# A change to a kernel

A Trainium2 kernel in raw Bass. Each change is traced through the code before it is run; then its result is given, and at the end why.

## The inputs

From the reference program:

~~~python
D_MODEL = 1024
BATCH = 1
SEQ = 1024
DEPTH = 1
D_SSM = 512
SSM_GROUP = 16
N_SSM_GROUPS = D_SSM // SSM_GROUP
SSM_STATE = 64
D_ATTN = D_MODEL - D_SSM
HEAD_DIM = 64
N_Q_HEADS = D_ATTN // HEAD_DIM
N_KV_HEADS = 2
Q_PER_KV = N_Q_HEADS // N_KV_HEADS
KV_DIM = N_KV_HEADS * HEAD_DIM
D_IN = D_SSM + D_ATTN + 2 * KV_DIM
WINDOW = 128
BLOCK = 128
N_BUCKETS = 32
MAX_DISTANCE = 128
D_FF = 2816
CONV_WIDTH = 3
N_MOD = 6
EPS = 1e-6
NEG_INF = -1e30
GRID_W = 64
CTX_LEN = 256
HG_DK = 128
HG_WIDTH = D_MODEL // 2
HG_HEADS = HG_WIDTH // HG_DK
HG_CHUNK = 64
SC_WIDTH = D_MODEL // 4
SC_TAPS = 3
SG_WIDTH = D_MODEL // 4
SG_HEADS = 4
SG_HEAD_DIM = SG_WIDTH // SG_HEADS
SG_CHUNK = 128
MIX_WIDTH = HG_WIDTH + SC_WIDTH + SG_WIDTH
HG_STATE_COLS = 3 * HG_WIDTH
IN_COLS = 5 * HG_WIDTH + 3 * SC_WIDTH + 2 * SG_WIDTH
ALPHA = (2 * DEPTH) ** 0.25
BETA = (8 * DEPTH) ** -0.25
TINY = 1e-30
O_Q = 3 * HG_WIDTH
O_G = 4 * HG_WIDTH
O_SC = 5 * HG_WIDTH
O_SG = O_SC + 3 * SC_WIDTH
def setup_inputs(seed=0):
    out = dict(first_inputs(seed))
    for name, value in second_inputs(seed + 1).items():
        if name != "x":
            out[name + "_2"] = value
    return out
def setup_inputs(seed=0):
    import zlib
    import numpy as np
    out = dict(_drawn_inputs(seed))
    spreads = {}
    factors = {'norm1_w': 3.841,
     'lam_re': 64.0,
     'lam_im': 29.76,
     'log_dt': 35.008,
     'ssm_b_re': 41.672,
     'ssm_b_im': 42.84,
     'ssm_c_re': 43.432,
     'ssm_c_im': 40.272,
     'b_glu': 8.0,
     'q_norm_w': 8.0,
     'k_norm_w': 8.0,
     'sinks': 173.711,
     'out_norm_ssm': 4.94,
     'out_norm_attn': 5.012,
     'norm2_w': 3.887,
     'conv_b': 8.0,
     'ctx_2': 85.911,
     'c_ctx_2': 5.48,
     'hg_norm_g_2': 2.819,
     'sg_ln_g_2': 2.716}
    for name, (base, spread) in spreads.items():
        noise = np.random.default_rng([zlib.crc32(name.encode()), seed]).standard_normal(out[name].shape)
        drawn = base * np.exp(spread * noise) if base else spread * noise
        out[name] = jnp.asarray(drawn.astype(out[name].dtype))
    for name, factor in factors.items():
        out[name] = (out[name] * factor).astype(out[name].dtype)
    return out
~~~

## The kernel

This version passes the check below. Parts that the changes do not touch are left out, as marked.

~~~python
import math
from contextlib import ExitStack
import numpy as np
import concourse.bass as bass
from concourse import mybir
F32 = mybir.dt.float32
BF16 = mybir.dt.bfloat16
I32 = mybir.dt.int32
U32 = mybir.dt.uint32
ALU = mybir.AluOpType
ACT = mybir.ActivationFunctionType
AX = mybir.AxisListType
P = 128
T = 1024
HALF = 512
D = 1024
KD = D // P
EPS = 1e-6
D_SSM, SSM_GROUP, N_GROUPS, SSM_STATE = 512, 16, 32, 64
U_TILES = D_SSM // P
S_TILES = N_GROUPS * SSM_STATE // P
SPU = S_TILES // U_TILES
HEAD_DIM, N_Q, N_KV = 64, 8, 2
# ... lines 24 to 27 left out
WINDOW = 128
# ... lines 29 to 32 left out
FT = D_FF // P
TAB = 32
GRID_W = 64
GRID_H = T // GRID_W
CTX = 256
TT = CTX + T
HG_DK, HG_HEADS, HG_WIDTH = 128, 4, 512
SC_WIDTH, SG_WIDTH, SG_HEADS, SG_HD = 256, 256, 4, 64
IN2 = 5 * HG_WIDTH + 3 * SC_WIDTH + 2 * SG_WIDTH
O_Q, O_G, O_SC = 3 * HG_WIDTH, 4 * HG_WIDTH, 5 * HG_WIDTH
# ... lines 43 to 47 left out
NCH = TT // CHUNK
CCH = CTX // CHUNK
# ... lines 50 to 55 left out
RB = 384
# ... lines 57 to 80 left out
class Kernel:
    def __init__(self, nc, ins, out, ctx):
        self.nc, self.ins, self.out, self.ctx = nc, ins, out, ctx
# ... lines 84 to 86 left out
        self.ident = self.sb("ident", [P, P])
        self.ones = self.sb("ones", [P, P])
        self.halves = self.sb("halves", [P, P])
        self.mod1 = self.sb("mod1", [P, 6, KD])
        self.mod2 = self.sb("mod2", [P, 6, KD, 2])
        self.gain = self.sb("gain", [P, 2, KD])
        self.cact = self.sb("cact", [P, 3, KD])
        self.xT = self.sb("xT", [P, KD, T])
# ... lines 95 to 104 left out
        self.ps = ctx.enter_context(nc.psum_tensor("ps", [P, 8, HALF], F32))
        self.mod_loaded = [self.sem(f"mod_loaded{i}") for i in range(2)]
        self.stage_ctx, self.stage_sems = ExitStack(), []
    def sb(self, name, shape, dt=F32):
        return self.ctx.enter_context(self.nc.sbuf_tensor(name, shape, dt))
    def sem(self, name):
        self.n_sems += 1
        s = self.stage_ctx.enter_context(self.nc.semaphore(f"{name}_{self.n_sems}"))
        self.stage_sems.append(s)
        return s
# ... lines 115 to 117 left out
            def _(sp):
                for s in self.stage_sems:
                    sp.sem_clear(s)
        self.stage_ctx.close()
        self.stage_ctx, self.stage_sems = ExitStack(), []
    def col(self, name, i=0, n=1):
        r = ROW_OF[name] + i
        return self.vec[:, r:r + n]
    def ar(self, at, *shape):
        n = int(np.prod(shape))
        assert at + n <= ARENA, (at, n)
        v = self.arena[:, at:at + n]
        names = "abcd"[:len(shape)]
        if len(shape) == 1:
            return v
        return v.rearrange(f"p ({' '.join(names)}) -> p {' '.join(names)}",
                           **{x: s for x, s in zip(names, shape)})
PASSES = ((0, 0), (0, 1), (1, 0))
def split_matmuls(pe, outs, lhs, rhs, n_k, start=True, stop=True, before=None):
    for kt in range(n_k):
# ... lines 138 to 144 left out
class WeightStream:
    def __init__(self, k, sources, used, raw_at, split_at, n_k=KD, width=P, whole=(), n_raw=2):
        self.sources, self.used, self.n_k, self.width, self.whole = sources, used, n_k, width, whole
        self.n_raw = n_raw
        self.exact = k.ar(split_at, 2, n_k, width)
        self.arrived = [16 * sum(len(x) for x in sources[n % n_raw:n + 1:n_raw]) for n in range(len(sources))]
        self.raw = k.ar(raw_at, n_raw, n_k, width)
        self.parts = k.ar(split_at, 2, n_k, width).rearrange("p a k n -> p (a k n)").bitcast(BF16)\
            .rearrange("p (r s k n) -> p r s k n", r=2, s=2, k=n_k)
        self.loaded = [k.sem(f"weights_in{i}") for i in range(n_raw)]
        self.hi_done, self.lo_done = map(k.sem, ("hi_done", "lo_done"))
# ... lines 156 to 168 left out
    def lo(self, dve, n):
        dve.wait_ge(self.hi_done, n + 1)
        if n in self.whole:
            if n >= 1:
                dve.wait_ge(self.lo_done, n)
            dve.sem_inc(self.lo_done, 1)
# ... lines 175 to 181 left out
def chained(eng, sem, start=0):
    count = [start]
    def link(instruction):
        count[0] += 1
        instruction.then_inc(sem, 1)
        eng.wait_ge(sem, count[0])
    return link
def stage_load(k):
    nc, ins = k.nc, k.ins
    raw = k.ar(0, N_VT, P)
    x_rows = k.ar(N_VT * P, T // P, D)
    rows_in, x_in, made, turned, copied = map(k.sem, ("rows_in", "x_in", "made", "turned", "copied"))
    def row_view(name, n):
        a = ins[name]
        flat = a.rearrange(" ".join("abcd"[:len(a.shape)]) + " -> (" + " ".join("abcd"[:len(a.shape)]) + ")")
        return flat
    loads = []
    for name, n in VECTORS:
        flat, at, done = row_view(name, n), ROW_OF[name], 0
        while done < n:
            m = min(n - done, P - (at + done) % P)
            tile, row = divmod(at + done, P)
            if name in ("q_norm_w", "k_norm_w"):
                for half in range(2):
                    loads.append((raw[row:row + 1, tile, half * HEAD_DIM:(half + 1) * HEAD_DIM],
                                  flat.rearrange("(a b) -> a b", a=1)))
            else:
                loads.append((raw[row:row + m, tile, :],
# ... lines 210 to 212 left out
    with nc.Block() as block:
        @block.sync
        def _(sp):
            for t in range(T // P):
# ... lines 217 to 224 stand in the diff
            pool.memset(k.ones[:, :], 1.0).then_inc(made, 1)
            pool.memset(k.eps[:, :], EPS).then_inc(made, 1)
            pool.memset(k.halves[:, :], 0.0).then_inc(made, 1)
            pool.wait_ge(made, 4)
            pool.affine_select(out=k.ident[:, :], in_=k.ident[:, :], compare_op=ALU.not_equal, fill=1.0,
# ... lines 230 to 234 left out
        def _(act):
            for dst, src in loads:
                act.dma_start(dst, src).then_inc(rows_in, 16)
        @block.tensor
        def _(pe):
            pe.wait_ge(made, 7)
            pe.wait_ge(rows_in, 16 * len(loads))
            for v in range(N_VT):
                n = min(P, N_ROWS - v * P)
                last = pe.transpose(k.ps[:, v // 4, (v % 4) * P:(v % 4) * P + n],
                                    raw[0:n, v, :], k.ident[0:n, 0:n])
            last.then_inc(turned, 1)
            pe.wait_ge(x_in, 16 * (T // P))
            unit = 0
            for f in range(KD):
                for g in groups:
                    if unit >= 6:
                        pe.wait_ge(copied, unit - 6 + 1 + 1)
                    bank = 2 + unit % 6
                    for n, t in enumerate(g):
                        last = pe.transpose(k.ps[:, bank, n * P:(n + 1) * P],
                                            x_rows[:, t, f * P:(f + 1) * P], k.ident[:, :])
                    last.then_inc(turned, 1)
                    unit += 1
        @block.vector
        def _(dve):
            dve.wait_ge(turned, 1)
            dve.tensor_copy(k.vec[:, 0:min(N_ROWS, 4 * P)], k.ps[:, 0, 0:min(N_ROWS, 4 * P)])
            dve.tensor_copy(k.vec[:, 4 * P:N_ROWS], k.ps[:, 1, 0:N_ROWS - 4 * P]).then_inc(copied, 1)
            for unit in range(2 * KD):
                f, g = divmod(unit, 2)
# ... lines 266 to 331 stand in the diff
        self.k, self.gain_index, self.src, self.dst, self.tiles, self.width = k, gain_index, src, dst, tiles, width
        self.shift, self.weight, self.scale, self.centre, self.split = shift, weight, scale, centre, split
        self.halves = [(a, min(a + HALF, tokens)) for a in range(0, tokens, HALF)]
        self.sq = k.ar(tmp_at, 4, HALF)
        self.rstd = k.ar(tmp_at + 2 * T, T)
        self.mean = k.ar(tmp_at + 3 * T, T)
        (self.sqd, self.used, self.normed, self.meaned, self.centred, self.v_ord, self.logged, self.rooted, self.hi_done,
         self.final, self.ready) = map(k.sem, ("sqd", "used", "normed", "meaned", "centred", "v_ord", "logged", "rooted",
                                               "hi_done", "final", "norm_ready"))
    def steps(self):
        return [(n, a, b, t) for n, (a, b) in enumerate(self.halves) for t in range(self.tiles)]
# ... lines 343 to 345 left out
    def pe(self, pe):
        k = self.k
        if self.centre:
            for n, a, b, t in self.steps():
                last = pe.matmul(self.sum_bank(2 + n), k.ones[:, :], self.src(t)[:, a:b], start=t == 0,
# ... lines 351 to 353 left out
        for i, (n, a, b, t) in enumerate(self.steps()):
# ... lines 355 to 357 left out
    def act_squares(self, act):
        for i, (n, a, b, t) in enumerate(self.steps()):
# ... lines 360 to 363 left out
            act.activation(self.sq[:, i % 4, 0:b - a], (self.dst if self.centre else self.src)(t)[:, a:b], ACT.Square)\
               .then_inc(self.sqd, 1)
    def act_root(self, act, n):
        a, b = self.halves[n]
        act.wait_ge(self.used, (n + 1) * self.tiles)
        act.activation(self.rstd[:, a:b], self.sum_bank(n), ACT.Ln, bias=self.k.eps[:, 0:1], scale=1.0 / self.width)\
# ... lines 370 to 418 left out
        def _(pe):
            norm.pe(pe)
        @block.scalar
        def _(act):
            norm.act_squares(act)
            norm.act_finish(act)
        @block.vector
        def _(dve):
            norm.dve_centre(dve)
            norm.dve_finish(dve)
# ... lines 429 to 439 left out
def stream_units(k, pe, stream, units, rhs, made, read, wait_parts=None):
# ... lines 441 to 463 left out
def stage_project(k):
    norm = norm1(k)
    nc, ins = k.nc, k.ins
# ... lines 467 to 469 left out
    made, read, v_made = map(k.sem, ("made", "read", "v_made"))
# ... lines 471 to 485 left out
        def _(sp):
            for n in range(units + 1):
                stream.load(sp, n)
# ... lines 489 to 502 left out
        def _(act):
            norm.act_squares(act)
            stream.hi(act, 0)
            stream.hi(act, 1)
            norm.act_finish(act)
            for n in range(2, units + 1):
                stream.hi(act, n)
# ... lines 510 to 524 left out
def stage_qk_norm(k):
# ... lines 526 to 529 left out
    sqd, summed, stat, root, v_ord = map(k.sem, ("sqd", "summed", "stat", "root", "v_ord"))
    with nc.Block() as block:
        @block.scalar
        def _(act):
            for n, (x, _) in enumerate(tiles):
                if n >= 2:
                    act.wait_ge(summed, n - 1)
                act.activation(sq[:, n % 2, :], x, ACT.Square).then_inc(sqd, 1)
                act.wait_ge(stat, n + 1)
                act.activation(rstd[:, n % 2, :], rstd[:, n % 2, :], ACT.Sqrt).then_inc(root, 1)
        @block.tensor
        def _(pe):
            for n in range(len(tiles)):
                pe.wait_ge(sqd, n + 1)
                if n >= 4:
                    pe.wait_ge(stat, n - 3)
                for half in range(2):
                    last = pe.matmul(k.ps[:, 2 * (n % 4) + half, :], k.halves[:, :],
                                     sq[:, n % 2, half * HALF:(half + 1) * HALF], start=True, stop=True)
                last.then_inc(summed, 1)
        @block.vector
        def _(dve):
            link = chained(dve, v_ord)
            for n, (x, w) in enumerate(tiles):
                r = rstd[:, n % 2, :]
                dve.wait_ge(summed, n + 1)
                dve.tensor_scalar(r, pair(k, n), 1.0 / HEAD_DIM, EPS, ALU.mult, ALU.add).then_inc(stat, 1)
                dve.wait_ge(root, n + 1)
                link(dve.reciprocal(r, r))
                link(dve.scalar_tensor_tensor(x, x, k.col(w), r, ALU.mult, ALU.mult))
A_Y = 0
A_BIAS = A_FREE
A_ATT = A_BIAS + N_Q * 2 * WINDOW
def stage_bias(k):
    nc, ins = k.nc, k.ins
    bias = k.ar(A_BIAS, N_Q, 2 * WINDOW)
    table, sel, rows = k.ar(A_ATT, N_Q), k.ar(A_ATT + 8, RB), k.ar(A_ATT + 8 + RB, RB)
# ... lines 567 to 570 left out
    loaded, ones_set, made, copied, stored, flip_set, fetched = map(
        k.sem, ("loaded", "ones_set", "made", "copied", "stored", "flip_set", "fetched"))
    with nc.Block() as block:
        @block.gpsimd
        def _(pool):
            pool.memset(flip, 0.0).then_inc(flip_set, 1)
            pool.wait_ge(flip_set, 1)
            pool.affine_select(out=flip, in_=flip, compare_op=ALU.not_equal, fill=1.0, base=1 - P,
                               pattern=[[1, P]], channel_multiplier=1).then_inc(flip_set, 1)
        @block.vector
        def _(dve):
            dve.memset(table[N_BUCKETS:N_BUCKETS + 1, :], 1.0).then_inc(ones_set, 1)
            dve.wait_ge(made, 1)
            dve.tensor_copy(rows[0:N_Q, :], k.ps[0:N_Q, 0, 0:RB]).then_inc(copied, 1)
            dve.wait_ge(made, 2)
            dve.tensor_copy(k.sink[:, :], k.ps[:, 1, 0:N_Q])
            dve.wait_ge(made, 3)
            dve.tensor_copy(bias.rearrange("p a b -> p (a b)"), k.ps[:, 2:6, :].rearrange("p b n -> p (b n)"))
# ... lines 589 to 602 left out
        def _(sp):
            sp.dma_start(table[0:N_BUCKETS, :], ins["rel_bias"]).then_inc(loaded, 16)
            sp.dma_start(sel[0:N_BUCKETS + 1, :], ins["bucket_sel"]).then_inc(loaded, 16)
            sp.dma_start(sink_row[0:1, :], ins["sinks"]).then_inc(loaded, 16)
            sp.wait_ge(copied, 1)
            sp.dma_start(rows_dram, rows[0:N_Q, :]).then_inc(stored, 16)
            sp.wait_ge(stored, 16)
            for h in range(N_Q):
                window = bass.AP(k.rows_dram, h * RB, [[1, P], [1, 2 * WINDOW]])
                sp.dma_start(mirrored[:, h, :], window).then_inc(fetched, 16)
def stage_attention(k):
    nc = k.nc
    q, kk, v = k.ar(A_Q, A_TILES, T), k.ar(A_K, N_KV, T), k.ar(A_V, NB, KV_DIM)
    bias = k.ar(A_BIAS, N_Q, 2 * WINDOW)
# ... lines 617 to 623 left out
    scored, softmaxed, turned, turned_read, mixed, mixed_read, maxed, exped, v_ord, sink_exp = map(
        k.sem, ("scored", "softmaxed", "turned", "turned_read", "mixed", "mixed_read", "maxed", "exped",
# ... lines 626 to 628 left out
    with nc.Block() as block:
        @block.tensor
        def _(pe):
            def scores(i):
# ... lines 633 to 636 left out
                for j in range(2):
                    h = 2 * t + j
                    rows = slice(64 * j, 64 * j + 64)
# ... lines 640 to 642 left out
            def mix(i):
# ... lines 644 to 652 left out
                last.then_inc(turned, 1)
# ... lines 654 to 670 left out
        def _(act):
            for i, (n, t) in enumerate(units):
                k0, nk = keys(n)
                act.wait_ge(maxed, i + 1)
                for j in range(2):
                    act.activation(probs[:, i % 2, j, 0:nk], logits[:, i % 2, j, 0:nk], ACT.Exp,
                                   bias=small[:, 1, j:j + 1], accum_out=small[:, 2, j:j + 1])
                    last = act.activation(small[:, 3, j:j + 1], k.sink[:, 2 * t + j:2 * t + j + 1], ACT.Exp,
                                          bias=small[:, 1, j:j + 1])
                last.then_inc(exped, 1)
                act.wait_ge(turned, i + 1)
                act.activation(probs_t[:, i % 2, :, :] if nk > P else probs_t[:, i % 2, 0:4:2, :],
                               k.ps[:, 4 + i % 2, :].rearrange("p (a b) -> p a b", b=P) if nk > P else
                               k.ps[:, 4 + i % 2, :].rearrange("p (a b) -> p a b", b=P)[:, 0:4:2, :],
                               ACT.Copy).then_inc(turned_read, 1)
# ... lines 686 to 715 left out
H_BT, H_CT = 0, 2 * S_TILES * P
# ... lines 717 to 721 left out
A_OUT = A_Z + 4 * T
A_S = A_OUT + 4 * T
# ... lines 724 to 748 left out
def stage_ssm_params(k):
    nc, ins = k.nc, k.ins
    h = views_hT(k)
    bt, ct = h(H_BT, 2, S_TILES, P), h(H_CT, 2, S_TILES, P)
# ... lines 753 to 759 left out
    loaded, made, spread, wide, turned, copied, v_ord, b_ord = map(
        k.sem, ("loaded", "made", "spread", "wide", "turned", "copied", "v_ord", "b_ord"))
    s = lambda i: small[:, i, :]
    (LR, DT, TH, N, R, X2, SN, CS, SIN, CM1, COS, MAG, AIM, AM1, DEN, FR, FI, T1, T2) = range(19)
    k.mag = s(MAG)
    k.powers = small[:, 19:19 + 10, :]
    k.tab, k.bt, k.ct = tab, bt, ct
    k.neg_powers = k.ssm_neg[:, :, :]
    lam_re, lam_im = k.col("lam_re", 0, S_TILES), k.col("lam_im", 0, S_TILES)
    with nc.Block() as block:
        @block.sync
        def _(sp):
            sp.dma_start(ldt[0:2, :], ins["log_dt"].rearrange("o (t k) -> (o k) t", k=2),
                         allow_slow_non_contiguous=True).then_inc(loaded, 16)
            for c, name in enumerate(("ssm_b_re", "ssm_b_im")):
                for half in range(2):
                    sp.dma_start(b_raw[64 * half:64 * half + 64, c],
                                 ins[name].rearrange("o (t k) p h -> (o k) p t h", k=2)[half]).then_inc(loaded, 16)
            for c, name in enumerate(("ssm_c_re", "ssm_c_im")):
                sp.dma_start(c_raw[:, c], ins[name].rearrange("o (j g) h p -> (o g h) j p", g=8)).then_inc(loaded, 16)
# ... lines 780 to 796 left out
        def _(pe):
# ... lines 798 to 801 left out
            for n in range(16):
                c, g = divmod(n % 8, 4)
                if n >= 7:
                    pe.wait_ge(copied, n - 6)
# ... lines 806 to 808 left out
                last.then_inc(turned, 1)
        @block.scalar
        def _(act):
            for n in range(16):
                c, g = divmod(n % 8, 4)
                act.wait_ge(turned, n + 1)
                act.activation((bt if n < 8 else ct)[:, c, 4 * g:4 * g + 4, :].rearrange("p a b -> p (a b)"),
                               k.ps[:, 1 + n % 7, :], ACT.Copy).then_inc(copied, 1)
        @block.vector
        def _(dve):
# ... lines 819 to 870 left out
            for c in range(2):
                for g in range(2):
                    rows = slice(64 * g, 64 * g + 64)
# ... lines 874 to 877 left out
            for c in range(2):
                for i in range(SPU):
                    for g in range(2):
                        m = row_mask[:, 2 * i + g:2 * i + g + 1]
                        link(ts(c_wide[:, c, i:S_TILES:SPU, 64 * g:64 * g + 64], c_raw[:, c],
                                m, 1.0 if c == 0 else -1.0, ALU.mult, ALU.mult))
            dve.sem_inc(wide, 1)
# ... lines 885 to 913 left out
def stage_ssm(k):
    nc = k.nc
    u = k.ar(A_U, U_TILES, T)
    tables, m_in, z, m_out, st = (k.ar(A_W, 3, 2, T), k.ar(A_IN, 4, T), k.ar(A_Z, 2, 2, T), k.ar(A_OUT, 4, T),
                                  k.ar(A_S, 2, 2, T))
    bu_made, in_done, in_added, scanned, out_done, out_added, y_made, y_sum, scaled, level, seeded, half_out = map(
        k.sem, ("bu_made", "in_done", "in_added", "scanned", "out_done", "out_added", "y_made",
                "y_sum", "scaled", "level", "seeded", "half_out"))
# ... lines 922 to 930 stand in the diff
                if i >= 1:
                    pe.wait_ge(in_done, 2 * i)
                for c in range(2):
                    for half in range(2):
                        last = pe.matmul(k.ps[:, 2 * c + half, :], k.bt[:, c, i, :],
                                         u[:, i // SPU, half * HALF:(half + 1) * HALF], start=True, stop=True)
                last.then_inc(bu_made, 1)
# ... lines 938 to 948 stand in the diff
                last.then_inc(y_made, 1)
            inputs(0)
            inputs(1)
            for i in range(N):
# ... lines 953 to 958 stand in the diff
                act.wait_ge(y_sum, j + 1)
                act.activation(u[:, j, :], u[:, j, :], ACT.Gelu_apprx_tanh)
            def table_level(i, l):
                w, n = tables[:, i % 3], POWERS[l]
                if l == 0:
                    if i >= 3:
                        act.wait_ge(out_done, i - 2)
                    act.activation(w[:, :, 0:TAB], k.tab[:, :, i, :], ACT.Copy).then_inc(seeded, 1)
# ... lines 967 to 969 left out
                act.activation(w[:, :, n:2 * n], w[:, :, 0:n], ACT.Copy,
                               scale=k.powers[:, 2 * l, i:i + 1]).then_inc(scaled, 1)
            for i in range(N):
                for l in range(L):
# ... lines 974 to 979 stand in the diff
            def table_level(i, l):
                if i >= N:
                    return
                w, n = tables[:, i % 3], POWERS[l]
# ... lines 984 to 988 left out
            def rotate_in(i):
                if i >= N:
# ... lines 991 to 1011 left out
                dve.tensor_tensor(m_out[:, 1, :], zz[:, 1, :], w[:, 1, :], ALU.mult).then_inc(half_out, 1)
                table_level(i + 2, 3)
                dve.tensor_tensor(m_out[:, 2, :], zz[:, 1, :], w[:, 0, :], ALU.mult)
                dve.tensor_tensor(m_out[:, 3, :], zz[:, 0, :], w[:, 1, :], ALU.mult).then_inc(out_done, 1)
# ... lines 1016 to 1022 stand in the diff
                    table_level(i, l)
                if i == 0:
                    rotate_in(0)
            for i in range(N):
                scan(i, 0)
                table_level(i + 2, 0)
                scan(i, 1)
                table_level(i + 2, 1)
                rotate_in(i + 1)
# ... lines 1032 to 1040 stand in the diff
                if i >= 2:
                    pool.wait_ge(out_done, i - 1)
                pool.wait_ge(in_done, 2 * i + 1)
                pool.tensor_tensor(z[:, i % 2, 0, :], m_in[:, 0, :], m_in[:, 1, :], ALU.add).then_inc(in_added, 1)
                pool.wait_ge(in_done, 2 * i + 2)
                pool.tensor_tensor(z[:, i % 2, 1, :], m_in[:, 2, :], m_in[:, 3, :], ALU.subtract).then_inc(in_added, 1)
            add_in(0)
            for i in range(N):
                if i + 1 < N:
# ... lines 1050 to 1057 left out
def split_tiles(k, act, dve, n, src, part, hi_done, lo_done):
    for t in range(n):
        if act is not None:
            act.activation(part(0, t), src(t), ACT.Copy).then_inc(hi_done, 1)
        else:
            dve.wait_ge(hi_done, t + 1)
            dve.tensor_tensor(part(1, t), src(t), part(0, t), ALU.subtract).then_inc(lo_done, 1)
def stage_glu(k):
    nc, ins = k.nc, k.ins
# ... lines 1067 to 1069 left out
    made, gated, z_hi, z_lo = map(k.sem, ("made", "gated", "z_hi", "z_lo"))
    src = ins["w_glu"].rearrange("o (k p) n -> p (o k) n", p=P)
    stream = WeightStream(k, [[src[:, :, n * P:(n + 1) * P]] for n in range(U_TILES)], made,
                          A_WG + 2 * U_TILES * D_SSM + U_TILES * T, A_WG, n_k=U_TILES)
    with nc.Block() as block:
        @block.sync
        def _(sp):
            for n in range(U_TILES):
                stream.load(sp, n)
        @block.tensor
        def _(pe):
            pe.wait_ge(z_lo, U_TILES)
            stream_units(k, pe, stream, U_TILES, lambda s, kt, half: zs(s, kt)[:, half * HALF:(half + 1) * HALF],
                         made, None)
        @block.scalar
        def _(act):
            split_tiles(k, act, None, U_TILES, lambda t: z[:, t, :], zs, z_hi, z_lo)
            for n in range(U_TILES):
                stream.hi(act, n)
                if n >= 1:
                    act.wait_ge(made, n)
                    act.activation(gate[:, n - 1, :], pair(k, n - 1), ACT.Sigmoid, bias=k.col("b_glu", n - 1)).then_inc(gated, 1)
            act.wait_ge(made, U_TILES)
            act.activation(gate[:, U_TILES - 1, :], pair(k, U_TILES - 1), ACT.Sigmoid,
                           bias=k.col("b_glu", U_TILES - 1)).then_inc(gated, 1)
        @block.vector
        def _(dve):
            split_tiles(k, None, dve, U_TILES, lambda t: z[:, t, :], zs, z_hi, z_lo)
            for n in range(U_TILES):
                stream.lo(dve, n)
            for n in range(U_TILES):
                dve.wait_ge(gated, n + 1)
                dve.tensor_tensor(z[:, n, :], z[:, n, :], gate[:, n, :], ALU.mult)
# ... lines 1103 to 1109 left out
def stage_out_projection(k, name, gate, residual_scale=None, src_at=None):
    nc, ins = k.nc, k.ins
    parts = lambda s, t: k.hT[:, s, t, 0:T]
    src = ins[name].rearrange("o (k p) n -> p (o k) n", p=P)
    made, read, v_ord, mix_hi, mix_lo = map(k.sem, ("made", "read", "v_ord", "mix_hi", "mix_lo"))
# ... lines 1115 to 1117 left out
        def _(sp):
            for n in range(KD):
                stream.load(sp, n)
        @block.tensor
        def _(pe):
            if src_at is not None:
                pe.wait_ge(mix_lo, KD)
            stream_units(k, pe, stream, KD, lambda s, kt, half: parts(s, kt)[:, half * HALF:(half + 1) * HALF], made, read)
        @block.scalar
        def _(act):
            if src_at is not None:
                split_tiles(k, act, None, KD, lambda t: k.ar(src_at, KD, T)[:, t, :], parts, mix_hi, mix_lo)
            for n in range(KD):
                stream.hi(act, n)
# ... lines 1132 to 1150 left out
def ffn_up(k, w_name, n_taps, convolve, finish, norm):
    nc, ins = k.nc, k.ins
# ... lines 1153 to 1156 left out
    src = ins[w_name].rearrange("o (k p) (s j n) -> j s p (o k) n", p=P, s=2, n=P)
    loaded, hi, lo, made, centre, conved, acted, g_hi, done = (
        [k.sem(f"{name}{b}") for b in range(2)] for name in
        ("loaded", "hi", "lo", "made", "centre", "conved", "acted", "g_hi", "done"))
    v_ord = k.sem("v_ord")
# ... lines 1162 to 1164 left out
    with nc.Block() as block:
        @block.sync
        def _(sp):
            with sp.Fori(0, FT // 2) as i:
                for b in range(2):
                    sp.wait_ge(lo[1 - b], i + 1)
                    for s in range(2):
                        sp.dma_start(raw[:, s], src[2 * i + b, s]).then_inc(loaded[b], 16)
        @block.tensor
        def _(pe):
            pe.sem_inc(made[0], 1)
            pe.sem_inc(made[1], 1)
# ... lines 1177 to 1193 left out
        def _(act):
            def split_hi(i, b):
                act.wait_ge(loaded[b], i * 32 + 32)
                act.wait_ge(made[b], i + 1)
                act.activation(w[:, b, :, 0], raw, ACT.Copy).then_inc(hi[b], 1)
            def unit(i, b):
# ... lines 1200 to 1206 left out
                act.activation(g[:, 0, 2 * i + b, :], c[0], ACT.Copy).then_inc(g_hi[b], 1)
# ... lines 1208 to 1219 left out
        def _(dve):
# ... lines 1221 to 1232 left out
            dve.sem_inc(done[0], 1)
            dve.sem_inc(done[1], 1)
            dve.sem_inc(lo[1], 1)
# ... lines 1236 to 1246 left out
def ffn_down(k, w_name, gate, residual_scale):
    nc, ins = k.nc, k.ins
# ... lines 1249 to 1252 left out
    src = ins[w_name].rearrange("o (k p) (m n) -> m p (o k) n", p=P, n=P)
    loaded, hi, lo, made, done, scaled = (
        [k.sem(f"{name}{b}") for b in range(2)] for name in ("loaded", "hi", "lo", "made", "done", "scaled"))
    with nc.Block() as block:
        @block.sync
        def _(sp):
            with sp.Fori(0, KD // 2) as i:
                for b in range(2):
                    sp.wait_ge(lo[1 - b], i + 1)
                    sp.dma_start(raw, src[2 * i + b]).then_inc(loaded[b], 16)
        @block.tensor
        def _(pe):
            pe.sem_inc(made[0], 1)
            pe.sem_inc(made[1], 1)
# ... lines 1267 to 1275 left out
        def _(act):
            with act.Fori(0, KD // 2) as i:
                for b in range(2):
                    act.wait_ge(loaded[b], i * 16 + 16)
                    act.wait_ge(made[b], i + 1)
                    act.activation(w[:, b, 0], raw, ACT.Copy).then_inc(hi[b], 1)
        @block.vector
        def _(dve):
# ... lines 1284 to 1293 left out
            dve.sem_inc(done[0], 1)
            dve.sem_inc(done[1], 1)
            dve.sem_inc(lo[1], 1)
# ... lines 1297 to 1305 left out
def conv_causal(k, engine, eng, j, c, p, sems):
    w = k.col("conv_w", 0, 6 * FT).rearrange("p (t s j) -> p t s j", t=3, s=2)
    bias = k.col("conv_b", 0, 2 * FT).rearrange("p (s j) -> p s j", s=2)
# ... lines 1309 to 1325 left out
    eng.sem_inc(conved, 1)
def finish_silu(k, engine, eng, c, p, g, sem):
    if engine == "scalar":
        eng.activation(c[1], c[1], ACT.Silu).then_inc(sem, 1)
    else:
        eng.tensor_tensor(g, c[0], c[1], ALU.mult).then_inc(sem, 1)
def conv_grid(k, engine, eng, j, c, p, sems):
    w = k.col("ffn_conv_w_2", 0, 9 * FT).rearrange("p (t j) -> p t j", t=9)
    if engine == "scalar":
        eng.activation(c[0], p[0], ACT.Identity, bias=k.col("ffn_conv_b_2", 0, FT)[:, bass.ds(j, 1)],
                       scale=w[:, 4, bass.ds(j, 1)]).then_inc(sems, 1)
# ... lines 1337 to 1339 left out
    src = p[0].rearrange("p (r c) -> p r c", c=GRID_W)
    n = 0
    for di in (-1, 0, 1):
        for dj in (-1, 0, 1):
# ... lines 1344 to 1348 left out
            eng.scalar_tensor_tensor(to, src[:, r0 + di:r1 + di, c0 + dj:c1 + dj],
                                     w[:, 3 * (di + 1) + dj + 1, bass.ds(j, 1)], to, ALU.mult, ALU.add).then_inc(v_ord, 1)
            n += 1
            eng.wait_ge(v_ord, base + n)
    eng.sem_inc(conved, 1)
def finish_gelu(k, engine, eng, c, p, g, sem):
    if engine == "scalar":
        eng.activation(c[0], c[0], ACT.Gelu).then_inc(sem, 1)
    else:
        eng.tensor_tensor(g, c[0], p[1], ALU.mult).then_inc(sem, 1)
# ... lines 1359 to 1370 left out
def stage_context(k):
    nc, ins = k.nc, k.ins
    rows = k.ar(0, CCH, D)
    loaded, turned, ones_set, masked, v_ord, exped, subtracted = map(
        k.sem, ("loaded", "turned", "ones_set", "masked", "v_ord", "exped", "subtracted"))
# ... lines 1376 to 1380 left out
        def _(sp):
            sp.dma_start(rows, ins["ctx_2"].rearrange("o (t p) d -> p (o t) d", p=P)).then_inc(loaded, 16)
        @block.tensor
        def _(pe):
            pe.wait_ge(loaded, 16)
            for f in range(KD):
                for t in range(CCH):
                    last = pe.transpose(k.ps[:, f // 2, (f % 2) * CTX + t * P:(f % 2) * CTX + (t + 1) * P],
                                        rows[:, t, f * P:(f + 1) * P], k.ident[:, :])
            last.then_inc(turned, 1)
        @block.scalar
        def _(act):
            act.wait_ge(subtracted, 1)
            act.activation(p_exp, p_exp, ACT.Exp).then_inc(exped, 1)
# ... lines 1395 to 1432 left out
def stage_short_conv(k):
    nc, ins = k.nc, k.ins
# ... lines 1435 to 1437 left out
    made, copied, used, x_ready, centre, v_ord = map(
        k.sem, ("made", "copied", "used", "x_ready", "centre", "v_ord"))
    parts = [(part, t) for t in range(n_t) for part in (1, 2, 0)]
    src = ins["w_in_2"].rearrange("o (k p) n -> p (o k) n", p=P)
    columns = [O_SC + part * SC_WIDTH + t * P for part, t in parts]
# ... lines 1443 to 1445 left out
        def _(sp):
            for n in range(len(parts)):
                stream.load(sp, n)
# ... lines 1449 to 1492 left out
def stage_spatial_gate(k):
    nc, ins = k.nc, k.ins
# ... lines 1495 to 1505 left out
    rows = k.ar(at, 2 * SG_WIDTH + SG_HEADS * P); at += 2 * SG_WIDTH + SG_HEADS * P
    stats = k.ar(at, 2, nb * SG_HEADS); at += 2 * nb * SG_HEADS
    mix = k.ar(B_MIX, KD, T)
    loaded, made, v_made, prep, copied, normed, mixed, v_ord, rooted, to_root = map(
        k.sem, ("loaded", "made", "v_made", "prep", "copied", "normed", "mixed", "v_ord", "rooted", "to_root"))
# ... lines 1511 to 1514 left out
        def _(sp):
            sp.dma_start(w, ins["w_in_2"].rearrange("o (k p) n -> p (o k) n", p=P)[:, :, O_SG:IN2]).then_inc(w_loaded, 16)
            sp.dma_start(ws, ins["sg_w_2"].rearrange("o g t s -> t (o g) s")).then_inc(loaded, 16)
            sp.dma_start(rows[0:1, 0:SG_WIDTH], ins["sg_ln_g_2"]).then_inc(loaded, 16)
            sp.dma_start(rows[0:1, SG_WIDTH:2 * SG_WIDTH], ins["sg_ln_b_2"]).then_inc(loaded, 16)
            sp.dma_start(rows[0:1, 2 * SG_WIDTH:], ins["sg_b_2"].rearrange("o g t -> o (g t)")).then_inc(loaded, 16)
# ... lines 1521 to 1596 left out
def stage_hgrn(k):
    nc, ins = k.nc, k.ins
# ... lines 1599 to 1646 left out
        s, _ = slot(job)
        return k.ps[:, 2 * s:2 * s + 2, :].rearrange("p b n -> p (b n)")
    made = [k.sem(f"made{i}") for i in range(3)]
# ... lines 1650 to 1672 left out
    with nc.Block() as block:
        @block.sync
        def _(sp):
            for n in range(5 * HG_HEADS):
                stream.load(sp, n)
        @block.tensor
        def _(pe):
            def front(n, piece, steps=(0, 1)):
# ... lines 1681 to 1686 left out
                if piece in (V0, V1):
                    chunks = range(8) if piece == V0 else range(8, NCH)
# ... lines 1689 to 1693 left out
                else:
                    first, end = {Z0: (0, T), Z1: (T, TT)}.get(piece, (CTX, TT))
# ... lines 1696 to 1771 left out
        def _(act):
# ... lines 1773 to 1776 left out
            def signal(job, done):
                s, use = slot(job)
                act.wait_ge(read[s], use + 1)
                act.sem_inc(done, 1)
            def front(n, piece):
# ... lines 1782 to 1785 left out
                if piece in (V0, V1):
                    chunks = slice(0, 8) if piece == V0 else slice(8, NCH)
# ... lines 1788 to 1796 left out
            def softplus_parts(n):
# ... lines 1798 to 1805 left out
                act.activation(l1, l1, ACT.Ln, bias=1.0).then_inc(l_ready, 1)
# ... lines 1807 to 1838 left out
            def inverse_root(n):
                job = (n, "ss", 0)
                wait_made(act, job)
                act.activation(root, banks(job), ACT.Ln, bias=k.eps[:, 0:1], scale=1.0 / HG_DK).then_inc(read[slot(job)[0]], 1)
# ... lines 1843 to 1890 left out
        def _(dve):
# ... lines 1892 to 1978 left out
            def chain_states(n):
# ... lines 1980 to 1996 left out
                dve.sem_inc(states_ready, 1)
                for i in range(2):
                    dve.sem_inc(read[slot((n, "kv", i))[0]], 1)
            def finish(h):
                dve.wait_ge(root_ready, h + 1)
                link(dve.tensor_tensor(root, o_ps, root, ALU.mult))
                dve.sem_inc(o_free, 1)
# ... lines 2004 to 2015 left out
            for n, (h, d) in enumerate(units):
# ... lines 2017 to 2044 left out
                dve.sem_inc(selected, 1)
                decayed_keys(n + 1)
            finish(HG_HEADS - 1)
def stage_starts(k):
    set_ = k.sem("starts_set")
    with k.nc.Block() as block:
        @block.gpsimd
        def _(pool):
            pool.memset(k.chunk_starts[:, :], 1.0).then_inc(set_, 1)
            pool.wait_ge(set_, 1)
            pool.memset(k.chunk_starts[:, 0:TT + 1:CHUNK], 0.0).then_inc(set_, 1)
# ... lines 2056 to 2064 left out
def stage_up2(k):
    norm = Norm(k, 0, lambda t: k.xT[:, t, :], lambda t: k.ar(4 * T, KD, T)[:, t, :], KD, D,
               shift=lambda t: k.mod2[:, 3, t, 0:1], weight=lambda t: k.gain[:, 0, t:t + 1],
               scale=(k.mod2[:, 4, :, 0], None), centre=True, tmp_at=0, split=lambda t, s: k.hT[:, s, t, 0:T])
    ffn_up(k, "ffn_up_2", 8, conv_grid, finish_gelu, norm)
def stage_down2(k):
    ffn_down(k, "ffn_down_2", lambda j: k.mod2[:, 5, bass.ds(j, 1), 0], ALPHA)
def stage_ln2(k):
    stage_ln(k, "ln2_g_2", "ln2_b_2")
def stage_store(k):
    nc = k.nc
    rows = k.ar(0, T // P, D)
    turned, copied, stored = map(k.sem, ("turned", "copied", "stored"))
    with nc.Block() as block:
        @block.tensor
        def _(pe):
            for n in range(2 * (T // P)):
                t, g = divmod(n, 2)
                if n >= 8:
                    pe.wait_ge(copied, n - 7)
                for i in range(4):
                    f = 4 * g + i
                    last = pe.transpose(k.ps[:, n % 8, i * P:(i + 1) * P], k.xT[:, f, t * P:(t + 1) * P], k.ident[:, :])
                last.then_inc(turned, 1)
        @block.vector
        def _(dve):
            for n in range(2 * (T // P)):
                t, g = divmod(n, 2)
                dve.wait_ge(turned, n + 1)
                dve.tensor_copy(rows[:, t, g * HALF:(g + 1) * HALF], k.ps[:, n % 8, :]).then_inc(copied, 1)
        @block.sync
        def _(sp):
            for t in range(T // P):
                sp.wait_ge(copied, 2 * t + 2)
                sp.dma_start(k.out[0, t * P:(t + 1) * P, :], rows[:, t, :]).then_inc(stored, 16)
            sp.wait_ge(stored, 16 * (T // P))
# ... lines 2101 to 2103 left out
    stage_mixer_norms, stage_out1, stage_up1, stage_down1,
    stage_starts, stage_context, stage_modulate2, stage_short_conv, stage_spatial_gate, stage_hgrn,
    stage_out2, stage_ln1, stage_up2, stage_down2, stage_ln2, stage_store,
]
MAX_STAGE_SEMS = 90
# ... lines 2109 to 2114 stand in the diff
                k.release_sems()
        k.stage_ctx.close()
def lay_out(inputs):
    arrays = {name: np.ascontiguousarray(a) for name, a in inputs.items()}
    arrays["bucket_sel"] = bucket_selection()
    return arrays
def kernel(**inputs):
# ... lines 2122 to 2125 left out
    ins = {name: nc.dram_tensor(f"{name}_dram", a.shape, mybir.dt.from_np(a.dtype), kind="ExternalInput").ap()
           for name, a in arrays.items()}
    out = nc.dram_tensor("out_dram", (1, T, D), F32, kind="ExternalOutput").ap()
    build_program(nc, ins, out)
    r = run_bass_kernel_spmd(nc, [{f"{name}_dram": a for name, a in arrays.items()}], core_ids=[0])
    return r.results[0]["out_dram"]
~~~

## The check

Each version is built for the chip and then run in the instruction-level simulator with its race detector on. The run must end, and the outputs must be finite and agree with the reference within bounds. A version can fail by a data race, a semaphore race, a deadlock, NaN or inf, wrong values, a read of memory that it has not written, or a refusal by the build. The simulator fills memory that was never written with NaN and refuses most reads of bytes that still belong to an earlier tile.

## Change 1, to the kernel above

~~~diff
--- before.py
+++ after.py
@@ -217,8 +217,8 @@
                 sp.dma_start(x_rows[:, t, :], ins["x"][0, t * P:(t + 1) * P, :]).then_inc(x_in, 16)
             sp.wait_ge(x_in, 16 * (T // P))
             sp.wait_ge(rows_in, 16 * len(loads))
-            for w, src, loaded in modulation_weights(k):
-                sp.dma_start(w, src[0]).then_inc(loaded, 16)
+            for m, (w, src) in enumerate(modulation_weights(k)):
+                sp.dma_start(w, src).then_inc(k.mod_loaded[m], 16)
         @block.gpsimd
         def _(pool):
             pool.memset(k.ident[:, :], 0.0).then_inc(made, 1)
@@ -266,66 +266,102 @@
                 dve.wait_ge(turned, unit + 2)
                 dve.tensor_copy(k.xT[:, f, g * HALF:(g + 1) * HALF],
                                 k.ps[:, 2 + unit % 6, :]).then_inc(copied, 1)
-M_ROWS = 0
 M_W = N_VT * P + T // P * D
-M_ROWS2 = M_W + 2 * KD * D
+M_ROW = M_W + 2 * KD * D
 def modulation_weights(k):
-    return [(k.ar(M_W + i * KD * D, KD, D), k.ins[name].rearrange("o (k p) (m n) -> m p (o k) n", p=P, m=6), k.mod_loaded[i])
-            for i, name in enumerate(("w_mod", "ada_w_2"))]
+    src = k.ins["w_mod"].rearrange("o (k p) (m n) -> m p (o k) n", p=P, m=6)
+    return [(k.ar(M_W + m * KD * D, KD, D), src[m]) for m in range(2)]
 def stage_modulation(k):
     nc = k.nc
-    loads = modulation_weights(k)
-    rows = [k.ar(M_ROWS, 6 * D)[0:1, :], k.ar(M_ROWS2, 6 * D)[0:2, :]]
-    vectors = [lambda kt: k.cact[:, 0, kt:kt + 1], lambda kt: k.cact[:, 1:3, kt]]
-    bias = [k.col(name, 0, 48) for name in ("b_mod", "ada_b_2")]
-    silu_c, turned = map(k.sem, ("silu_c", "turned"))
-    made = [k.sem(f"made{i}") for i in range(2)]
-    copied = [k.sem(f"copied{i}") for i in range(2)]
-    def out_banks(i):
-        return k.ps[0:1 + i, 2 * i:2 * i + 2, :]
+    weights = [w for w, _ in modulation_weights(k)]
+    row = k.ar(M_ROW, 2 * D)[0:1, :]
+    silu_c, made, copied, turned = map(k.sem, ("silu_c", "made", "copied", "turned"))
     with nc.Block() as block:
-        @block.sync
-        def _(sp):
-            with sp.Fori(0, 5) as m:
-                for i, (w, src, loaded) in enumerate(loads):
-                    sp.wait_ge(made[i], m + 1)
-                    sp.dma_start(w, src[m + 1]).then_inc(loaded, 16)
         @block.tensor
         def _(pe):
             pe.wait_ge(silu_c, 1)
-            with pe.Fori(0, 6) as m:
-                for i, (w, _, loaded) in enumerate(loads):
-                    pe.wait_ge(copied[i], m + 1)
-                    pe.wait_ge(loaded, m * 16 + 16)
-                    for kt in range(KD):
-                        for half in range(2):
-                            last = pe.matmul(out_banks(i)[:, half, :], vectors[i](kt), w[:, kt, half * HALF:(half + 1) * HALF],
-                                             start=kt == 0, stop=kt == KD - 1)
-                    last.then_inc(made[i], 1)
-            for i in range(2):
-                pe.wait_ge(copied[i], 7)
-                for f in range(48):
-                    last = pe.transpose(k.ps[:, 4 + i, (1 + i) * f:(1 + i) * (f + 1)], rows[i][:, f * P:(f + 1) * P],
-                                        k.ident[0:1 + i, 0:1 + i])
+            for m in range(2):
+                pe.wait_ge(k.mod_loaded[m], 16)
+                for kt in range(KD):
+                    for half in range(2):
+                        last = pe.matmul(k.ps[0:1, 2 * m + half, :], k.cact[:, 0, kt:kt + 1],
+                                         weights[m][:, kt, half * HALF:(half + 1) * HALF], start=kt == 0, stop=kt == KD - 1)
+                last.then_inc(made, 1)
+            for m in range(2):
+                pe.wait_ge(copied, m + 1)
+                for f in range(m * KD, (m + 1) * KD):
+                    last = pe.transpose(k.ps[:, 4, f:f + 1], row[:, f * P:(f + 1) * P], k.ident[0:1, 0:1])
             last.then_inc(turned, 1)
         @block.scalar
         def _(act):
             act.activation(k.cact[:, :, :], k.vec[:, 0:3 * KD].rearrange("p (c f) -> p c f", c=3),
                            ACT.Silu).then_inc(silu_c, 1)
-            act.sem_inc(copied[0], 1)
-            act.sem_inc(copied[1], 1)
-            with act.Fori(0, 6) as m:
-                for i in range(2):
-                    act.wait_ge(made[i], m + 1)
-                    act.activation(rows[i][:, bass.ds(m * D, D)], out_banks(i).rearrange("p b n -> p (b n)"), ACT.Copy)\
-                       .then_inc(copied[i], 1)
+            for m in range(2):
+                act.wait_ge(made, m + 1)
+                act.activation(row[:, m * D:(m + 1) * D], k.ps[0:1, 2 * m:2 * m + 2, :].rearrange("p b n -> p (b n)"),
+                               ACT.Copy).then_inc(copied, 1)
         @block.vector
         def _(dve):
             dve.wait_ge(turned, 1)
-            dve.tensor_tensor(k.mod1[:, :, :].rearrange("p m f -> p (m f)"), k.ps[:, 4, 0:48], bias[0], ALU.add)
-            for c in range(2):
-                dve.tensor_tensor(k.mod2[:, :, :, c].rearrange("p m f -> p (m f)"),
-                                  k.ps[:, 5, 0:96].rearrange("p (f c) -> p f c", c=2)[:, :, c], bias[1], ALU.add)
+            dve.tensor_tensor(k.mod1[:, 0:2, :].rearrange("p m f -> p (m f)"), k.ps[:, 4, 0:2 * KD],
+                              k.col("b_mod", 0, 2 * KD), ALU.add)
+class LateModulation:
+    def __init__(self, k, row_at):
+        self.k = k
+        w1, w2 = (k.ins[name].rearrange("o (k p) n -> p (o k) n", p=P) for name in ("w_mod", "ada_w_2"))
+        self.chunks = [(w1[:, :, c:c + HALF], 1, c // P) for c in range(2 * D, 6 * D, HALF)] + \
+                      [(w2[:, :, c:c + HALF], 2, c // P) for c in range(0, 6 * D, HALF)]
+        self.w = [k.xT[:, 4 * i:4 * i + 4, :].rearrange("p a b -> p (a b)").rearrange("p (k n) -> p k n", k=KD)
+                  for i in range(2)]
+        self.row = k.ar(row_at, HALF)
+        self.rows, self.columns = k.ps[:, 6, :], k.ps[:, 7, :]
+        self.kept, self.back, self.made, self.copied, self.turned = map(k.sem, ("kept", "back", "made", "copied", "turned"))
+        self.loaded = [k.sem(f"loaded{i}") for i in range(2)]
+    def sync(self, sp):
+        k = self.k
+        sp.dma_start(k.x_kept, k.xT[:, :, :]).then_inc(self.kept, 16)
+        sp.wait_ge(self.kept, 16)
+        for c, (src, _, _) in enumerate(self.chunks):
+            if c >= 2:
+                sp.wait_ge(self.made, c - 1)
+            sp.dma_start(self.w[c % 2], src).then_inc(self.loaded[c % 2], 16)
+        sp.wait_ge(self.made, len(self.chunks))
+        sp.dma_start(k.xT[:, :, :], k.x_kept).then_inc(self.back, 16)
+        sp.wait_ge(self.back, 16)
+    def turn(self, pe, c):
+        _, m, f0 = self.chunks[c]
+        first = f0 if m == 1 else 6 * KD + 2 * f0
+        pe.wait_ge(self.copied, c + 1)
+        for f in range(HALF // P):
+            last = pe.transpose(self.columns[:, first + m * f:first + m * (f + 1)], self.row[0:m, f * P:(f + 1) * P],
+                                self.k.ident[0:m, 0:m])
+        last.then_inc(self.turned, 1)
+    def pe(self, pe, c):
+        _, m, _ = self.chunks[c]
+        vectors = (lambda kt: self.k.cact[:, 0, kt:kt + 1]) if m == 1 else (lambda kt: self.k.cact[:, 1:3, kt])
+        pe.wait_ge(self.loaded[c % 2], 16 * (c // 2 + 1))
+        if c >= 1:
+            pe.wait_ge(self.copied, c)
+        for kt in range(KD):
+            last = pe.matmul(self.rows[0:m, :], vectors(kt), self.w[c % 2][:, kt, :], start=kt == 0, stop=kt == KD - 1)
+        last.then_inc(self.made, 1)
+        if c >= 1:
+            self.turn(pe, c - 1)
+    def act(self, act, c):
+        m = self.chunks[c][1]
+        act.wait_ge(self.made, c + 1)
+        if c >= 1:
+            act.wait_ge(self.turned, c)
+        act.activation(self.row[0:m, :], self.rows[0:m, :], ACT.Copy).then_inc(self.copied, 1)
+    def dve(self, dve):
+        k = self.k
+        dve.wait_ge(self.turned, len(self.chunks))
+        dve.tensor_tensor(k.mod1[:, 2:6, :].rearrange("p m f -> p (m f)"), self.columns[:, 2 * KD:6 * KD],
+                          k.col("b_mod", 2 * KD, 4 * KD), ALU.add)
+        for c in range(2):
+            dve.tensor_tensor(k.mod2[:, :, :, c].rearrange("p m f -> p (m f)"),
+                              self.columns[:, 6 * KD:18 * KD].rearrange("p (f c) -> p f c", c=2)[:, :, c],
+                              k.col("ada_b_2", 0, 6 * KD), ALU.add)
 class Norm:
     def __init__(self, k, gain_index, src, dst, tiles, width, shift, weight, scale, centre=False, tokens=T, tmp_at=0,
                  split=None):
@@ -922,9 +958,15 @@
     N = S_TILES
     L = len(POWERS)
     bu = [k.ps[:, 2 * c:2 * c + 2, :].rearrange("p b n -> p (b n)") for c in range(2)]
-    def y_banks(j):
-        return 4 + 2 * (j % 2)
+    y_ps = k.ps[:, 4:6, :]
+    late = LateModulation(k, A_S + 4 * T)
+    def late_chunks(i):
+        n = len(late.chunks)
+        return range(i * n // N, (i + 1) * n // N)
     with nc.Block() as block:
+        @block.sync
+        def _(sp):
+            late.sync(sp)
         @block.tensor
         def _(pe):
             def inputs(i):
@@ -938,11 +980,11 @@
             def outputs(i):
                 j = i // SPU
                 pe.wait_ge(out_added, 2 * i + 2)
-                if i % SPU == 0 and j >= 2:
-                    pe.wait_ge(y_sum, j - 1)
+                if i % SPU == 0 and j >= 1:
+                    pe.wait_ge(y_sum, j)
                 for c in range(2):
                     for half in range(2):
-                        last = pe.matmul(k.ps[:, y_banks(j) + half, :], k.ct[:, c, i, :],
+                        last = pe.matmul(y_ps[:, half, :], k.ct[:, c, i, :],
                                          st[:, i % 2, c, half * HALF:(half + 1) * HALF],
                                          start=i % SPU == 0 and c == 0, stop=i % SPU == SPU - 1 and c == 1,
                                          skip_group_check=True)
@@ -953,6 +995,9 @@
                 if i + 2 < N:
                     inputs(i + 2)
                 outputs(i)
+                for c in late_chunks(i):
+                    late.pe(pe, c)
+            late.turn(pe, len(late.chunks) - 1)
         @block.scalar
         def _(act):
             def gelu(j):
@@ -974,6 +1019,12 @@
                     table_level(i, l)
                 if i >= 2 * SPU - 1 and i % SPU == SPU - 1:
                     gelu(i // SPU - 1)
+                if i >= 4:
+                    for c in late_chunks(i - 4):
+                        late.act(act, c)
+            for i in range(N - 4, N):
+                for c in late_chunks(i):
+                    late.act(act, c)
             gelu(U_TILES - 1)
         @block.vector
         def _(dve):
@@ -1016,7 +1067,7 @@
             def skip(j):
                 dve.wait_ge(y_made, SPU * (j + 1))
                 dve.scalar_tensor_tensor(u[:, j, :], u[:, j, :], k.col("ssm_d", j),
-                                         k.ps[:, y_banks(j):y_banks(j) + 2, :].rearrange("p b n -> p (b n)"),
+                                         y_ps.rearrange("p b n -> p (b n)"),
                                          ALU.mult, ALU.add).then_inc(y_sum, 1)
             for i in range(2):
                 for l in range(L):
@@ -1032,9 +1083,10 @@
                 table_level(i + 2, 2)
                 rotate_out(i)
                 table_level(i + 2, 4)
-                if i >= SPU and i % SPU == 1:
+                if i >= SPU and i % SPU == 0:
                     skip(i // SPU - 1)
             skip(U_TILES - 1)
+            late.dve(dve)
         @block.gpsimd
         def _(pool):
             def add_in(i):
@@ -2109,6 +2161,7 @@
 def build_program(nc, ins, out):
     with ExitStack() as ctx:
         k = Kernel(nc, ins, out, ctx)
+        k.x_kept = nc.dram_tensor("x_kept", (P, KD, T), F32, kind="Internal").ap()
         for stage in STAGES:
             stage(k)
             if len(k.stage_sems) > MAX_STAGE_SEMS:
~~~

### Trace

1. Hunks in order.
 - `stage_load` loads two slices of `w_mod` on `k.mod_loaded[m]`.
 - `stage_modulation` is cut to m = 0, 1: banks 0-3 for rows, bank 4 for columns, `row` of 2D at `M_ROW`, and semaphores `made`, `copied`, `turned`.
 - `LateModulation` is new: `k.xT` becomes a two-slot weight buffer, with DRAM `x_kept`, banks 6 and 7, and a `row` of 512 in the arena.
 - `stage_ssm` keeps y in banks 4-5 only, and `outputs` waits `y_sum` at `j`.
 - PE gets `late.pe` per iteration. ACT gets `late.act` four iterations late.
 - DVE moves `skip` to `i % SPU == 0` and adds `late.dve`. SP gets `late.sync`.
 - `build_program` adds `k.x_kept`.

2. Reduced modulation. PE waits `silu_c` 1 and `mod_loaded[0]` 16, then runs 16 matmuls into partition 0 of banks 0 and 1 and raises `made` to 1. For m=1 it uses banks 2 and 3 and `made` 2. ACT waits `made` m+1 and copies 1024 values into `row[:, m*D:(m+1)*D]`. PE waits `copied` m+1 and transposes f = 8m..8m+7 into bank 4 columns 0-15. `turned` follows the last of them, since matmuls complete in program order. DVE adds 16 columns into `mod1[:, 0:2]`. No bank is shared while open. This part holds, and each semaphore takes at most 16 per DMA.

3. Late indices. `chunks` has (6144-2048)/512 = 8 entries from `w_mod` and 12 from `ada_w_2`, 20 in all. First group: f0 = 16, 20, ..., 44, giving columns 16..47, read as `2 * KD:6 * KD` = 16:48. Second group: first = 48 + 2*f0, from 48 up to 143, read as 48:144. The pair order (f, c) matches `rearrange("p (f c) -> p f c", c=2)`. The slot `xT[:, 4i:4i+4, :]` has 4096 elements = 8 x 512. The indices agree.

4. Is x safe in `xT`? SP stores `xT` and waits `kept` 16 before the first load. Load c waits `made` c-1, so matmuls of chunk c-2, the last user of slot c%2, are complete. The two slots have separate `loaded` semaphores, so one slot's partial counts cannot meet the other's wait. Restoring waits `made` 20 and then `back` 16. Closed by `sp.wait_ge(self.made, len(self.chunks))`.

5. Rows and row. Matmul c waits `copied` c, so bank 6 has been read. `act(c)` waits `made` c+1 and `turned` c, so the transposes of chunk c-1 have finished reading `row`. Between these two methods alone: `pe(c)` raises `made`, then turns c-1; `act(c)` needs both. There is no cycle inside the pair. The fp32 matmul and transpose operands start at partition 0, as before. An fp32 transpose with m=2 overwrites its columns, and nothing accumulates in bank 7.

6. y in one pair of banks. `outputs(4)` waits `y_sum` 1, from `skip(0)` at the end of DVE iteration 4. `skip(0)` waits `y_made` 4, from `outputs(3)`. DVE iteration 4 calls `rotate_in(5)`, which needs `inputs(5)`, issued in PE iteration 3. `outputs(4)` comes in PE iteration 4, after `inputs(6)`. So the moved `skip` has its sources. At ACT i=7, `gelu(0)` waits `y_sum` 1, which is also available.

7. The remaining question is whether PE may wait on an ACT that runs four iterations late. PE iteration i runs `inputs(i + 2)`, `outputs(i)`, then `late.pe` for `late_chunks(i)`. With n=20, N=16 the ranges are: i=0 {0}, i=1 {1}, i=2 {2}, i=3 range(60//16, 80//16) = {3, 4}, i=4 {5}.
 ACT iteration i runs all five `table_level(i, l)`, then `late.act` for `late_chunks(i - 4)`. So `act(0)` is at ACT 4, `act(1)` at 5, `act(2)` at 6, and `act(3)`, `act(4)` at 7.

8. First trip: `pe(1)` in PE iteration 1 waits `copied` 1, from ACT 4. ACT 4 needs the tables of 4, whose DVE halves are `table_level(i + 2, l)` in DVE iteration 2. The DVE order there is scan(2,0), level 0, scan(2,1), level 1, `rotate_in(3)`, level 2, `rotate_out(2)` with level 3 inside, level 4. `rotate_in(3)` needs `inputs(3)`, which PE issued at the start of iteration 1. This passes. Likewise `pe(3)` in PE 3 waits `copied` 3, from ACT 6, hence DVE 4 and `rotate_in(5)`, fed by `inputs(5)` at the head of PE 3. That is exactly enough, with no slack.

9. The second chunk in PE iteration 3: `pe(4)` has `if c >= 1: pe.wait_ge(self.copied, c)`, so `copied` must reach 4. Increments 1..4 come from `act(0)`..`act(3)`, and `act(3)` stands in ACT iteration 7, after `table_level(7, 0..4)`. ACT level 3 reads `w[:, :, 0:n]` with n = 256. Its upper half is finished by DVE `table_level(7, 2)`, called in DVE iteration 5 after `rotate_in(6)`. `rotate_in(6)` consumes the PSUM product of `inputs(6)`. `inputs(6)` is issued in PE iteration 4, behind the stalled `pe(4)`.

10. The exact wait lines in `table_level` and `rotate_in` are left out. Their need follows from data: `scale=k.powers` copies of `w[:, :, 0:n]` require the previous level, and `rotate_in` requires `bu_made`, the only semaphore for `bu`. Without them the original would race. Could another source of `copied` help? Only `late.act` increments it. Could ACT reach `late.act` earlier? The queue is strict FIFO for ScalarE, as the Trainium skill's PSUM page states, and the table levels come first in the loop. `bu` has one pair per c in banks 0-3, and `inputs(5)` was the last issued, so `bu_made` stops at 6 while `rotate_in(6)` needs 7.

11. The cycle is: PE `pe(4)` on `copied` 4; ACT 7 level 3 on DVE level 2 of table 7; DVE `rotate_in(6)` on `bu_made` 7; PE `inputs(6)` behind `pe(4)`. No timing breaks it. SP then waits at chunk 6 for `made` 5 and stays there too. Pool waits for `in_done` of 6.

12. Other places: `late.turn` of chunk 19 after the loop and ACT's tail over i = 12..15 cover chunks 15..19, so counts would total 20. `late.dve` reads bank 7 after `turned` 20. The arena end of `row` is guarded by the assert in `ar`; the value of `A_S` plus `ARENA` is not printed.

13. Weighing: nothing before `stage_ssm` shows a fault, and the accesses up to PE iteration 3 are ordered. The wait cycle at chunk 4 occurs on every schedule. The residual doubt lies in the unprinted waits and the arena sum. The forecast is a hang in `stage_ssm`.

Verdict before the run: it deadlocks (chance of passing: 5 in 100).

### Result

The version deadlocked.

~~~text
DeadlockException: Deadlock detected!
simulate(): machine quiescent with 46 timeline(s) still parked — deadlock:
  core 0 I-3133: parked on SemWait { wait: SyncWait { sync_type: semaphore, id: 173, ant_name: Some("made_74"), wait_mode: sem_ge_imm, wait_value: Some(5), wait_reg: None }, receive_overhead_ns: 0 }
  core 0 I-3270: parked on SemWait { wait: SyncWait { sync_type: semaphore, id: 174, ant_name: Some("copied_75"), wait_mode: sem_ge_imm, wait_value: Some(4), wait_reg: None }, receive_overhead_ns: 29 }
  core 0 I-3726: parked on SemWait { wait: SyncWait { sync_type: semaphore, id: 168, ant_name: Some("level_69"), wait_mode: sem_ge_imm, wait_value: Some(38), wait_reg: None }, receive_overhead_ns: 8 }
[cut]
~~~

## Trying a fix

Steps 9 and 11 found this cycle. `copied_75` at 4 is `pe(4)`, `level_69` at 38 is ACT's table 7, level 3 (5 * 7 + 3), and `made_74` at 5 is SP's chunk 6. The message is cut. `late.act` has to run three iterations late.

~~~diff
--- before.py
+++ after.py
@@ -1020,8 +1020,8 @@
                 if i >= 2 * SPU - 1 and i % SPU == SPU - 1:
                     gelu(i // SPU - 1)
-                if i >= 4:
-                    for c in late_chunks(i - 4):
+                if i >= 3:
+                    for c in late_chunks(i - 3):
                         late.act(act, c)
-            for i in range(N - 4, N):
+            for i in range(N - 3, N):
                 for c in late_chunks(i):
                     late.act(act, c)
~~~

`act(3)` moves to ACT iteration 6, whose tables need DVE iteration 4 and so only `inputs(5)`, already issued before `pe(4)`. The same holds for every doubled chunk. In return, ACT iteration i + 3 waits for PE iteration i, which needs tables only up to i + 2, so no reverse cycle appears. The tail still brings `copied` to 20. The remaining risk is an unprinted wait or a fault in the later stages that the hang hid. Chance of passing: 88 in 100.

The patched version passed the check.

The patched version passed, so the wait cycle is gone and the check found no fault in later stages behind it; it was not run on a chip. The patch cures the fault, with its two places, the loop and its tail, tested together. One sentence of the try is too wide: where PE iteration i holds two chunks, the second one's wait on `copied` needs `late.act` of the first, which stands in ACT iteration i + 3 behind the tables of i + 3. This closes no cycle, because those tables need only DVE iteration i + 1 and so `inputs(i + 2)`, which PE issued at the head of iteration i. It gives up one iteration of the distance at which ACT trails PE, and keeps the late modulation and its 20 chunks. The reading of `level_69`, 5 * 7 + 3, and the claims about what tables need rest on left-out lines of `table_level` and `rotate_in` and on `POWERS`.

## Why change 1 failed

The rule comes from the code and the message: a wait must not sit ahead, on its own queue, of work that its increment depends on. Before the change, the printed waits of PE in `stage_ssm` were on `in_done`, `out_added` and `y_sum`, and none was on side work that ACT does behind its table levels.

A chip would hang too (not run): the waits are in the program, and the debugging page of the Trainium skill names unsatisfiable semaphore waits as a cause of hangs.

The trace in hindsight. The forecast before the run was right, by the true cause. Steps 7 to 11 decided it: ranges {3, 4} in PE iteration 3, `act(3)` in ACT iteration 7, and the way back to `inputs(6)`. Recounted: 3·20//16 = 3, 4·20//16 = 5, and `inputs(0)` to `inputs(5)` make six.

Steps 9 and 10 rested on left-out waits in `table_level` and `rotate_in`, and on `POWERS`, which is not printed. The wait for `level_69` supports the table wait; the `bu_made` value is not in the printed part of the message. Step 8 called the path through `inputs(5)` exactly enough for `pe(3)`; the patched version puts `act(3)` on that same path, and it passed. Step 12 left the arena end open: the build got past it, so the sum fits.

To carry over. When side work is spread unevenly over a software pipeline and one engine handles it some iterations late, trace the iteration that holds two chunks. Its second wait, like any other, must not need an increment that lies behind main-loop work the waiting engine has yet to issue.
